# A change to a kernel

A Trainium2 kernel in Tile for eight cores. Each change is traced through the code before it is run; then its result is given, and at the end why.

## The inputs

From the reference program:

~~~python
D_MODEL = 1024
BATCH = 1
SEQ = 128
DEPTH = 2
DEC_BATCH = 1
DEC_SEQ = 256
PAST_LEN = 128
GRID_W = 64
N_ATTN_LAYERS = (DEPTH + 1) // 2
N_FOURIER_LAYERS = DEPTH // 2
HEAD_DIM = 64
ATTN_WIDTH = D_MODEL // 2
N_HEADS = ATTN_WIDTH // HEAD_DIM
N_KV_HEADS = N_HEADS // 4
KV_GROUPS = N_HEADS // N_KV_HEADS
KV_WIDTH = N_KV_HEADS * HEAD_DIM
WINDOW = 128
Q_BLOCK = 128
POOL_WINDOWS = (2, 4, 8, 16)
POOL_GROUPS = len(POOL_WINDOWS)
POOL_WIDTH = D_MODEL // 2
POOL_GROUP_DIM = POOL_WIDTH // POOL_GROUPS
MIX_IN_A = ATTN_WIDTH + 2 * KV_WIDTH + POOL_WIDTH
MIX_OUT_A = ATTN_WIDTH + POOL_WIDTH
FOURIER_GROUPS = 4
FOURIER_WIDTH = D_MODEL
FOURIER_GROUP_DIM = FOURIER_WIDTH // FOURIER_GROUPS
N_EXPERT_GROUPS = 4
EXPERTS_PER_GROUP = 4
N_EXPERTS = N_EXPERT_GROUPS * EXPERTS_PER_GROUP
TOP_K = 2
D_EXPERT = D_MODEL // 2
ROPE_THETA = 10000.0
EPS = 1e-6
NEG = -1e30
kernel_name = "hybrid_dit_window_pool_fourier_hmoe_step"
~~~

The reference program's inputs, by name, type and shape, before any split over the cores:

~~~text
x_prompt: bfloat16 [1, 128, 1024]
x_sample: bfloat16 [1, 256, 1024]
cache_k: bfloat16 [1, 1, 128, 2, 64]
cache_v: bfloat16 [1, 1, 128, 2, 64]
c: bfloat16 [1, 1024]
c_ctx: bfloat16 [1024]
ada_w: bfloat16 [2, 1024, 6144]
ada_b: bfloat16 [2, 6144]
norm_mix: bfloat16 [2, 1024]
norm_ffn: bfloat16 [2, 1024]
a_w_in: bfloat16 [1, 1024, 1280]
a_q_norm: bfloat16 [1, 64]
a_k_norm: bfloat16 [1, 64]
a_sink: bfloat16 [1, 8]
pool_w: bfloat16 [1, 4, 128, 128]
pool_scale: bfloat16 [1, 512]
a_w_out: bfloat16 [1, 1024, 1024]
f_w_in: bfloat16 [1, 1024, 1024]
f_w_out: bfloat16 [1, 1024, 1024]
router_g_w: bfloat16 [2, 1024, 4]
router_g_b: bfloat16 [2, 4]
router_e_w: bfloat16 [2, 1024, 16]
router_e_b: bfloat16 [2, 16]
moe_w1: bfloat16 [2, 16, 1024, 512]
moe_w3: bfloat16 [2, 16, 1024, 512]
moe_w2: bfloat16 [2, 16, 512, 1024]
~~~

## The kernel

This version passes the check below. Lines that stand in the diff are not repeated here, as marked.

~~~python
# ... lines 1 to 4 stand in the diff
from concourse.kernels.custom_comms import mesh
F32 = mybir.dt.float32
BF = mybir.dt.bfloat16
FH = mybir.dt.float16
ALU = mybir.AluOpType
ACT = mybir.ActivationFunctionType
AX = mybir.AxisListType
G8 = [list(range(8))]
EIGHT = ("core_a", "core_b", "hbm")
def input_shard_spec():
    return {
        "c": (None, EIGHT),
        "c_ctx": (EIGHT,),
        "ada_w": (None, EIGHT, None),
        "cache_k": (None, None, None, "core_a", None),
        "cache_v": (None, None, None, "core_a", None),
        "a_sink": (None, EIGHT),
        "pool_w": (None, ("core_a", "core_b"), None, "hbm"),
        "pool_scale": (None, EIGHT),
        "f_w_in": (None, None, ("core_a", "core_b")),
        "moe_w1": (None, EIGHT, None, None),
        "moe_w3": (None, EIGHT, None, None),
        "moe_w2": (None, EIGHT, None, None),
    }
def _constants():
# ... lines 30 to 44 stand in the diff
    rot = np.zeros((128, 128))
    for p in range(128):
        d = p % 64
        pos = (t // 64) if d < 32 else (t % 64)
        i = d % 32
        a = pos * fr[i % 16]
        cos[p], sin[p] = np.cos(a), np.sin(a)
        if i < 16:
            rot[p + 16, p] = -1.0
# ... lines 54 to 60 stand in the diff
            n = np.arange(T)
            lo = np.clip(n - w // 2, 0, T)
            hi = np.clip(n + w // 2, 0, T)
            m = ((n[None, :] >= lo[:, None]) & (n[None, :] < hi[:, None])) / (hi - lo)[:, None]
            return (m - np.eye(T)).T
        ms = mat(256).reshape(2, 128, 256).transpose(1, 0, 2).reshape(128, 512)
        pool.append(np.concatenate([mat(128), ms], 1))
    f["pool"] = np.stack(pool).astype(fh)
    n = np.arange(256)
    an = 2 * np.pi * (np.outer(n, n) % 256) / 256
    cc, sc = np.cos(an) / 16, np.sin(an) / 16
    ch = []
    for h in range(2):
        m = np.concatenate([cc[:, h * 128 : h * 128 + 128], sc[:, h * 128 : h * 128 + 128]], 1)
        ch.append(m.reshape(2, 128, 256).transpose(1, 0, 2).reshape(128, 512))
# ... lines 76 to 98 stand in the diff
        return sb.tile(shape, dt, name=name, tag=tag or name)
    def e_(name, shape, dt=F32, tag=None):
        return scratch[0].tile(shape, dt, name=name, tag=tag or name)
    def w_(name, shape, dt=F32):
        return wp.tile(shape, dt, name=name)
    def bank(shape, dt=F32):
# ... lines 105 to 233 stand in the diff
        P.tensor_copy(e[:, :, 0:16], src[:, :, 0:1].to_broadcast([128, 8, 16]))
        P.tensor_copy(e[:, :, 16:48], src[:, :, 1:2].to_broadcast([128, 8, 32]))
# ... lines 236 to 290 stand in the diff
    vu = e_("vu", [128, 3, 192], FH)
    for i in range(3):
        b = bank([128, 192])
        for k in range(8):
            mm(b[:], h0[:, k, i * 128 : i * 128 + 128], wvu[:, k, :], k == 0, k == 7)
# ... lines 296 to 302 stand in the diff
    mm(pb[:, 128:384], vu[:, 1, 64:192], poolm[:, 128:384], True, False)
    mm(pb[:, 128:384], vu[:, 2, 64:192], poolm[:, 384:640], False, True)
    pooled = e_("pooled", [128, 384], FH)
    S.copy(pooled[:], pb[:])
# ... lines 307 to 313 stand in the diff
        n = 128 if i == 0 else 384
        s = bank([128, n])
        if i == 0:
# ... lines 317 to 323 stand in the diff
        nm = w_("nm", [128, 1])
        V.tensor_scalar(nm[:], m[:], snk[:], -1.0, ALU.max, ALU.mult)
        pe = w_("pe", [128, 384], FH)
        den = w_("den", [128, 1])
        esk = w_("esk", [128, 1])
        S.activation(pe[:, 0:n], s[:], ACT.Exp, bias=nm[:], accum_out=den[:])
        S.activation(esk[:], snk[:], ACT.Exp, bias=nm[:])
# ... lines 331 to 337 stand in the diff
        (V.tensor_copy if i % 2 else S.copy)(pT[:, i, 0:n], b[:, 0:n])
        o = ob[0:64, i * 128 : i * 128 + 128]
        if i == 0:
            mm(o, vu[:, 0, 0:64], pT[:, 0, 0:128])
        else:
            mm(o, vu[:, 1, 0:64], pT[:, i, 0:128], True, False)
# ... lines 344 to 397 stand in the diff
            for r in range(8):
                mm(o[:, j, :], w[:, r, j * 128 : j * 128 + 128], src[:, r, :], r == 0, r == 7)
        return o
    def norm_mod(x, gs, sh, nm, f32=False):
        q = w_("nsq", [128, 8, 48], BF)
        S.activation(q[:], x[:], ACT.Square)
        a = w_("na", [128, 8, 48])
        P.tensor_tensor(a[:], x[:], gs[:], ALU.mult)
        b = bank([128, 48])
# ... lines 407 to 413 stand in the diff
        hf = None
        if f32:
            hf = t_("hf" + nm, [128, 8, 48])
            P.tensor_tensor(hf[:], a[:], sh[:], ALU.add)
        return h16, hf
    def route(l, hf):
        b = bank([48, 20])
        mm(b[:], one1[:], brf[l][:], True, False)
        for k in range(8):
            mm(b[:], hf[:, k, :], wrf[l][:, k, :], False, k == 7)
        L = w_("rL", [48, 20])
        V.tensor_copy(L[:], b[:])
        gm = w_("rgm", [48, 1])
        V.tensor_reduce(gm[:], L[:, 0:4], AX.X, ALU.max)
        ngm = w_("rngm", [48, 1])
        V.tensor_scalar(ngm[:], gm[:], -1.0, None, ALU.mult)
        eg = w_("reg", [48, 4])
        gsum = w_("rgs", [48, 1])
        S.activation(eg[:], L[:, 0:4], ACT.Exp, bias=ngm[:], accum_out=gsum[:])
        pen = w_("rpen", [48, 4])
        V.tensor_scalar(pen[:], L[:, 0:4], gm[:], -1.0, ALU.is_ge, ALU.add)
        lm = w_("rlm", [48, 4, 4])
        V.scalar_tensor_tensor(lm[:], pen[:].unsqueeze(2).to_broadcast([48, 4, 4]), 1e30, L[:, 4:20].rearrange("p (a b) -> p a b", a=4), ALU.mult, ALU.add)
        t8 = w_("rt8", [48, 8])
        lf = lm[:].rearrange("p a b -> p (a b)")
        V.max(t8[:], lf)
        nm1 = w_("rnm", [48, 1])
        V.tensor_scalar(nm1[:], t8[:, 0:1], -1.0, None, ALU.mult)
        e = w_("re", [48, 16])
        S.activation(e[:], lf, ACT.Exp, bias=nm1[:])
        es = w_("res", [48, 16])
        ssum = w_("rss", [48, 1])
        V.scalar_tensor_tensor(es[:], lf, t8[:, 1:2], e[:], ALU.is_ge, ALU.mult, accum_out=ssum[:])
        V.tensor_tensor(ssum[:], ssum[:], gsum[:], ALU.mult)
        V.reciprocal(ssum[:], ssum[:])
# ... lines 449 to 571 stand in the diff
~~~

## The check

Each version is built for the chip and then run in the instruction-level simulator with its race detector on. The run must end, and the outputs must be finite and agree with the reference within bounds. A version can fail by a data race, a semaphore race, a deadlock, NaN or inf, wrong values, a read of memory that it has not written, or a refusal by the build. The simulator fills memory that was never written with NaN and refuses most reads of bytes that still belong to an earlier tile. Tile gives a tile its slot at its first write; tiles of one tag take their slots in the order in which the code first writes them, while other ready work may be reordered; a deadlock over slots is found when the kernel is built.

## Change 1, to the kernel above

~~~diff
--- before.py
+++ after.py
@@ -1,4 +1,5 @@
 import numpy as np
+from contextlib import ExitStack
 import ml_dtypes
 import concourse.bass as bass
 from concourse import mybir
@@ -30,15 +31,13 @@
     f = {}
     bf, fh = ml_dtypes.bfloat16, np.float16
     eye = np.eye(128, dtype=np.float32)
-    f["idb"] = eye.astype(bf)
-    f["idh"] = eye.astype(fh)
     t = np.arange(256)
     band = np.where(np.abs(t[:, None] - t[None, :]) <= 128, 0.0, -1e30)
-    f["band"] = band.reshape(2, 128, 256).transpose(1, 0, 2).astype(bf)
-    blk = np.zeros((128, 128), np.float32)
-    blk[:64, :64] = 1
-    blk[64:, 64:] = 1
-    f["blk"] = blk.astype(bf)
+    band = band.reshape(2, 128, 256).transpose(1, 0, 2).reshape(128, 512)
+    blk2 = np.zeros((128, 2), np.float32)
+    blk2[:64, 0] = 1
+    blk2[64:, 1] = 1
+    f["kb"] = np.concatenate([eye, band, blk2], 1).astype(bf)
     fr = 10000.0 ** (-np.arange(16, dtype=np.float64) / 16)
     cos = np.zeros((128, 256))
     sin = np.zeros((128, 256))
@@ -54,7 +53,9 @@
         else:
             rot[p - 16, p] = 1.0
     f["rope"] = np.stack([cos, sin], 1).astype(np.float32)
-    f["rot"] = rot.astype(np.float32)
+    tri = (np.arange(128)[:, None] < np.arange(128)[None, :]).astype(np.float32)
+    iota = np.tile(1000.0 + np.arange(128), (128, 1))
+    f["kh"] = np.concatenate([eye, tri, iota, rot], 1).astype(fh)
     pool = []
     for w in (2, 4, 8, 16):
         def mat(T):
@@ -76,23 +77,28 @@
     f["chan"] = np.stack(ch).astype(fh)
     a1 = 2 * np.pi * (np.outer(n[:128], n[:128]) % 128) / 128
     r1 = 1 / np.sqrt(128.0)
-    pr = np.concatenate([np.cos(a1) * r1, -np.sin(a1) * r1], 1)
-    sm = np.stack([cc, -sc], 0).reshape(2, 2, 128, 256).transpose(2, 0, 1, 3).reshape(128, 1024)
-    f["dft"] = np.concatenate([pr, sm], 1).astype(fh)
+    tok = np.array([(0, 16 * r + t) if t < 16 else (1, 32 * r + t - 16) for r in range(8) for t in range(48)])
+    D = np.zeros((2, 384, 384))
+    for st, (cm, sm) in enumerate(((np.cos(a1) * r1, np.sin(a1) * r1), (cc, sc))):
+        ix = np.where(tok[:, 0] == st)[0]
+        D[0][np.ix_(ix, ix)] = cm[np.ix_(tok[ix, 1], tok[ix, 1])]
+        D[1][np.ix_(ix, ix)] = -sm[np.ix_(tok[ix, 1], tok[ix, 1])]
+    f["dft"] = D.reshape(2, 3, 128, 384).transpose(2, 1, 0, 3).reshape(128, 2304).astype(fh)
     return f
 def kernel(tc, ins, outs):
     nc = tc.nc
     C = {k: nc.inline_tensor(v, name="cst_" + k) for k, v in _constants().items()}
     pid = nc.sync.partition_id()
-    from contextlib import ExitStack
     with ExitStack() as st:
         sb = st.enter_context(tc.sbuf_pool(name="sb", bufs=1))
         wp = st.enter_context(tc.sbuf_pool(name="wp", bufs=2))
         ps = st.enter_context(tc.psum_pool(name="ps", bufs=8))
+        st.enter_context(tc.manual_schedule(engines={mybir.EngineType.SP}))
         _body(nc, tc, ins, outs, C, pid, sb, wp, ps, st)
 def _body(nc, tc, ins, outs, C, pid, sb, wp, ps, st):
     V, S, P, T = nc.vector, nc.scalar, nc.gpsimd, nc.tensor
     dma = nc.sync.dma_start
+    I32 = mybir.dt.int32
     early_cm = tc.sbuf_pool(name="early", bufs=1)
     scratch = [early_cm.__enter__()]
     def t_(name, shape, dt=F32, tag=None):
@@ -105,129 +111,137 @@
         return ps.tile(shape, dt, name="bk")
     def mm(out, lhsT, rhs, start=True, stop=True):
         T.matmul(out, lhsT, rhs, start=start, stop=stop)
-    def const(name, shape, dt, src=None, al=None):
-        x = (al or t_)(name, shape, dt)
-        s = C[name][:] if src is None else src
-        if len(shape) == 3 and len(s.shape) == 2:
-            s = s.rearrange("p (a b) -> p a b", a=shape[1])
-        dma(out=x[:], in_=s)
-        return x
-    eps = t_("eps", [128, 1])
-    V.memset(eps[:], 1e-6)
-    tl = t_("tl", [128, 1])
-    S.activation(tl[:], eps[:], ACT.Ln)
-    def rsq(out, in_, scale, p=128):
-        S.activation(out, in_, ACT.Ln, scale=scale, bias=eps[0:p, :])
-        S.activation(out, out, ACT.Exp, scale=-0.5)
+    queue = []
+    def bulk(out, in_):
+        i = dma(out=out, in_=in_).ins
+        if len(queue) >= 2:
+            tc.add_manual_dep(i, queue[-2].name, mybir.DependencyInfo(mybir.DependencyClass.Sync, mybir.DependencyReason.DATA), reason="pace")
+        queue.append(i)
+    def bcast(out, in_, **kw):
+        with tc.collective(replica_groups=G8, shared_outs=[out], sems=1) as cc:
+            (sem,) = cc.sems
+            cc.remote_dma_broadcast_einops(out, in_, remote_sem=sem, **kw)
+            cc.wait_inc(sem, 16, acquire=[out])
+    def rsq(out, in_, scale, shape):
+        m = w_("rq_m", shape)
+        y = out
+        u = w_("rq_u", shape)
+        V.tensor_scalar(m[:], in_, scale, 1e-6, ALU.mult, ALU.add)
+        V.tensor_scalar(y.bitcast(I32), m[:].bitcast(I32), 1, None, ALU.logical_shift_right)
+        V.tensor_scalar(y.bitcast(I32), y.bitcast(I32), -1, 0x5F3759DF, ALU.mult, ALU.add)
+        for _ in range(2):
+            V.tensor_tensor(u[:], y, y, ALU.mult)
+            V.scalar_tensor_tensor(u[:], u[:], -0.5, m[:], ALU.mult, ALU.mult)
+            V.scalar_tensor_tensor(y, u[:], 1.5, y, ALU.add, ALU.mult)
     cT = t_("cT", [128, 2], BF)
     dma(out=cT[:, 0:1], in_=ins["c_ctx"][:].rearrange("(p a) -> p a", a=1))
     dma(out=cT[:, 1:2], in_=ins["c"][0].rearrange("(p a) -> p a", a=1))
     ada = {}
-    def load_ada(l, i):
-        ada[l, i] = t_("ada%d%d" % (l, i), [128, 3072], BF, ("w1_10", "w3_10")[i])
-        if l == 0 and i == 0:
-            dma(out=ada[l, i][:, 0:2048], in_=ins["ada_w"][l, :, 0:2048])
-        else:
-            dma(out=ada[l, i][:], in_=ins["ada_w"][l, :, i * 3072 : i * 3072 + 3072])
-    load_ada(0, 0)
+    ada[0, 0] = t_("ada00", [128, 3072], BF, "w1_10")
+    ada[0, 1] = t_("ada01", [128, 3072], BF, "w3_10")
+    dma(out=ada[0, 0][:, 0:2048], in_=ins["ada_w"][0, :, 0:2048])
     xt = e_("xt", [128, 3, 1024], BF)
     dma(out=xt[:, 0, :], in_=ins["x_prompt"][0])
-    dma(out=xt[:, 1:3, :], in_=ins["x_sample"][0].rearrange("(a p) d -> p a d", p=128))
+    xs = ins["x_sample"][0].rearrange("(a p) d -> p a d", p=128)
+    dma(out=xt[:, 1, :], in_=xs[:, 0])
+    dma(out=xt[:, 2, :], in_=xs[:, 1])
+    kh = t_("kh", [128, 512], FH)
+    dma(out=kh[:], in_=C["kh"][:])
+    idh, tri, iota, rot = (kh[:, 128 * i : 128 * i + 128] for i in range(4))
     rows = e_("rows", [128, 128], BF)
     dma(out=rows[0:96, :], in_=ins["ada_b"].rearrange("l (c p) -> (l c) p", p=128))
     dma(out=rows[96:112, :], in_=ins["norm_mix"].rearrange("l (c p) -> (l c) p", p=128))
     dma(out=rows[112:128, :], in_=ins["norm_ffn"].rearrange("l (c p) -> (l c) p", p=128))
-    idb = const("idb", [128, 128], BF)
-    idh = const("idh", [128, 128], FH)
+    kb = t_("kb", [128, 642], BF)
+    dma(out=kb[:], in_=C["kb"][:])
+    idb, band, blk2 = kb[:, 0:128], kb[:, 128:640].rearrange("p (a b) -> p a b", a=2), kb[:, 640:642]
     win = ins["a_w_in"][0].rearrange("(k p) n -> p k n", p=128)
     wqk = e_("wqk", [128, 8, 128], BF)
     wvu = e_("wvu", [128, 8, 192], BF)
     wkv = e_("wkv", [128, 8, 256], BF)
-    dma(out=wqk[:, :, 0:64], in_=win[:, :, bass.ds(pid * 64, 64)])
-    dma(out=wqk[:, :, 64:128], in_=win[:, :, bass.ds((pid // 4) * 64 + 512, 64)])
-    dma(out=wvu[:, :, 0:64], in_=win[:, :, bass.ds((pid // 4) * 64 + 640, 64)])
-    dma(out=wvu[:, :, 64:192], in_=win[:, :, bass.ds((pid // 2) * 128 + 768, 128)])
+    bulk(wqk[:, :, 0:64], win[:, :, bass.ds(pid * 64, 64)])
+    bulk(wqk[:, :, 64:128], win[:, :, bass.ds((pid // 4) * 64 + 512, 64)])
+    bulk(wvu[:, :, 0:64], win[:, :, bass.ds((pid // 4) * 64 + 640, 64)])
+    bulk(wvu[:, :, 64:192], win[:, :, bass.ds((pid // 2) * 128 + 768, 128)])
+    xo = e_("xo", [48, 1024], BF)
+    dma(out=xo[0:16, :], in_=ins["x_prompt"][0, bass.ds(pid * 16, 16), :])
+    dma(out=xo[16:48, :], in_=ins["x_sample"][0, bass.ds(pid * 32, 32), :])
     gq = t_("gq", [128, 1], BF)
     dma(out=gq[0:64, :], in_=ins["a_q_norm"][0].rearrange("(p a) -> p a", a=1))
     dma(out=gq[64:128, :], in_=ins["a_k_norm"][0].rearrange("(p a) -> p a", a=1))
-    rope = const("rope", [128, 2, 256], F32, al=e_)
-    rot = const("rot", [128, 128], F32, al=e_)
-    blk = const("blk", [128, 128], BF, al=e_)
-    band = const("band", [128, 2, 256], BF, al=e_)
+    rope = e_("rope", [128, 2, 256])
+    dma(out=rope[:], in_=C["rope"][:])
     sink = t_("sink", [128, 1], BF)
     dma(out=sink[:], in_=ins["a_sink"][0:1, 0:1].to_broadcast([128, 1]))
     ckv = e_("ckv", [128, 2, 64], BF)
     dma(out=ckv[:, 0, :], in_=ins["cache_k"][0, 0, :, 0, :])
     dma(out=ckv[:, 1, :], in_=ins["cache_v"][0, 0, :, 0, :])
-    poolm = const("pool", [128, 640], FH, C["pool"][bass.ds(pid // 2, 1)].rearrange("a p n -> (a p) n"), al=e_)
+    poolm = e_("poolm", [128, 640], FH)
+    dma(out=poolm[:], in_=C["pool"][bass.ds(pid // 2, 1)].rearrange("a p n -> (a p) n"))
     pw = e_("pw", [128, 64], BF)
     dma(out=pw[:], in_=ins["pool_w"][0, 0])
     osc = t_("osc", [128, 1], BF)
     V.memset(osc[0:64, :], 1.0)
     dma(out=osc[64:128, :], in_=ins["pool_scale"][0].rearrange("(p a) -> p a", a=1))
-    dma(out=ada[0, 0][:, 2048:3072], in_=ins["ada_w"][0, :, 2048:3072])
-    load_ada(0, 1)
-    xo = e_("xo", [48, 1024], BF)
-    dma(out=xo[0:16, :], in_=ins["x_prompt"][0, bass.ds(pid * 16, 16), :])
-    dma(out=xo[16:48, :], in_=ins["x_sample"][0, bass.ds(pid * 32, 32), :])
+    bulk(ada[0, 0][:, 2048:3072], ins["ada_w"][0, :, 2048:3072])
+    for i in range(2):
+        bulk(ada[0, 1][:, 1536 * i : 1536 * i + 1536], ins["ada_w"][0, :, 3072 + 1536 * i : 4608 + 1536 * i])
+    bulk(wkv[:], win[:, :, 512:768])
+    kg = e_("kg", [128, 64], BF)
+    dma(out=kg[:], in_=ins["a_k_norm"][0:1, :].to_broadcast([128, 64]))
     wout = t_("wout", [128, 8, 1024], BF)
-    dma(out=wout[0:64], in_=ins["a_w_out"][0, 0:512].rearrange("(r p) n -> p r n", p=64))
-    dma(out=wout[64:128], in_=ins["a_w_out"][0, 512:1024].rearrange("(r p) n -> p r n", p=64))
+    for i in range(2):
+        for h in range(2):
+            bulk(wout[64 * i : 64 * i + 64, 4 * h : 4 * h + 4], ins["a_w_out"][0, 512 * i + 256 * h : 512 * i + 256 * h + 256].rearrange("(r p) n -> p r n", p=64))
     wr = [t_("wr%d" % l, [128, 8, 20], BF) for l in range(2)]
     br = [t_("br%d" % l, [1, 20], BF) for l in range(2)]
-    for l in range(2):
-        dma(out=wr[l][:, :, 0:4], in_=ins["router_g_w"][l].rearrange("(k p) n -> p k n", p=128))
-        dma(out=wr[l][:, :, 4:20], in_=ins["router_e_w"][l].rearrange("(k p) n -> p k n", p=128))
+    def load_router(l):
+        bulk(wr[l][:, :, 0:4], ins["router_g_w"][l].rearrange("(k p) n -> p k n", p=128))
+        bulk(wr[l][:, :, 4:20], ins["router_e_w"][l].rearrange("(k p) n -> p k n", p=128))
         dma(out=br[l][:, 0:4], in_=ins["router_g_b"][l : l + 1])
         dma(out=br[l][:, 4:20], in_=ins["router_e_b"][l : l + 1])
+    load_router(0)
     W1, W3, W2 = {}, {}, {}
-    def load_moe(l):
-        for e in range(2):
-            g = "%d%d" % ((0, 0) if (l, e) == (1, 1) else (l, e))
-            W1[l, e] = t_("w1_%d%d" % (l, e), [128, 8, 512], BF, "w1_" + g)
-            W3[l, e] = t_("w3_%d%d" % (l, e), [128, 8, 512], BF, "w3_" + g)
-            W2[l, e] = t_("w2_%d%d" % (l, e), [128, 4, 1024], BF, "w2_" + g)
-            for W, nm in ((W1, "moe_w1"), (W3, "moe_w3")):
-                for h in range(2):
-                    dma(out=W[l, e][:, 4 * h : 4 * h + 4, :], in_=ins[nm][l, e, 512 * h : 512 * h + 512].rearrange("(k p) n -> p k n", p=128))
+    def load_moe(l, e):
+        g = "%d%d" % ((0, 0) if (l, e) == (1, 1) else (l, e))
+        W1[l, e] = t_("w1_%d%d" % (l, e), [128, 8, 512], BF, "w1_" + g)
+        W3[l, e] = t_("w3_%d%d" % (l, e), [128, 8, 512], BF, "w3_" + g)
+        W2[l, e] = t_("w2_%d%d" % (l, e), [128, 4, 1024], BF, "w2_" + g)
+        for W, nm in ((W1, "moe_w1"), (W3, "moe_w3")):
             for h in range(2):
-                dma(out=W2[l, e][:, 2 * h : 2 * h + 2, :], in_=ins["moe_w2"][l, e, 256 * h : 256 * h + 256].rearrange("(k p) n -> p k n", p=128))
-    load_moe(0)
-    dma(out=wkv[:], in_=win[:, :, 512:768])
-    kg = e_("kg", [128, 64], BF)
-    dma(out=kg[:], in_=ins["a_k_norm"][0:1, :].to_broadcast([128, 64]))
+                bulk(W[l, e][:, 4 * h : 4 * h + 4, :], ins[nm][l, e, 512 * h : 512 * h + 512].rearrange("(k p) n -> p k n", p=128))
+        for h in range(2):
+            bulk(W2[l, e][:, 2 * h : 2 * h + 2, :], ins["moe_w2"][l, e, 256 * h : 256 * h + 256].rearrange("(k p) n -> p k n", p=128))
+    load_moe(0, 0)
+    load_moe(0, 1)
     sl = t_("sl", [128, 2])
-    sc = t_("sc", [128, 2, 2], FH)
-    S.activation(sl[:], cT[:], ACT.Exp, scale=-1.0)
-    V.tensor_scalar(sl[:], sl[:], 1.0, None, ALU.add)
-    V.reciprocal(sl[:], sl[:])
-    V.tensor_tensor(sl[:], sl[:], cT[:], ALU.mult)
-    V.tensor_copy(sc[:, 0, :], sl[:])
-    V.tensor_tensor(sc[:, 1, :], sl[:], sc[:, 0, :], ALU.subtract)
-    rps = bank([128, 128], BF)
-    T.transpose(rps[:], rows[:], idb[:])
+    th0 = t_("th0", [128, 2])
+    sc = t_("sc", [128, 4], FH)
+    S.activation(th0[:], cT[:], ACT.Tanh, scale=0.5)
+    V.tensor_scalar(sl[:], cT[:], 0.5, None, ALU.mult)
+    V.scalar_tensor_tensor(sl[:], th0[:], 1.0, sl[:], ALU.add, ALU.mult)
+    V.tensor_copy(sc[:, 0:2], sl[:])
+    V.tensor_tensor(sc[:, 2:4], sl[:], sc[:, 0:2], ALU.subtract)
+    M = [t_("M%d" % l, [128, 48, 2]) for l in range(2)]
     rowT = t_("rowT", [128, 128])
-    S.copy(rowT[:], rps[:])
-    M = [t_("M%d" % l, [128, 48, 2]) for l in range(2)]
     def mods(l, c0, n, tag):
-        a = bank([128, n, 2])
+        a = bank([128, n, 4])
         for i in range(n):
             q = (c0 + i) % 24
             w = ada[l, (c0 + i) // 24][:, q * 128 : q * 128 + 128]
-            mm(a[:, i, :], w, sc[:, 0, :], True, False)
-            mm(a[:, i, :], w, sc[:, 1, :], False, True)
-        snd = t_("ms" + tag, [128, n * 2])
+            mm(a[:, i, :], w, sc[:])
+        lo = t_("ml" + tag, [128, n, 2])
+        snd = t_("ms" + tag, [128, n, 2])
         rcv = t_("mr" + tag, [128, 8, n * 2])
-        V.tensor_copy(snd[:], a[:].rearrange("p n c -> p (n c)"))
-        mesh.tile_mesh_allgather_device(tc, rcv[:], snd[:], "R p f -> S p R f", replica_groups=G8)
+        S.copy(lo[:], a[:, :, 2:4])
+        V.tensor_tensor(snd[:], a[:, :, 0:2], lo[:], ALU.add)
+        bcast(rcv[:], snd[:].rearrange("p n c -> p (n c)"), repeat="R p f -> S p R f")
         m = M[l][:, c0 : c0 + n, :]
         V.tensor_reduce(m.rearrange("p n c -> p (n c)"), rcv[:].rearrange("p r f -> p f r"), AX.X, ALU.add)
         V.tensor_tensor(m, m, rowT[:, 48 * l + c0 : 48 * l + c0 + n].unsqueeze(2).to_broadcast([128, n, 2]), ALU.add)
-    def gs_of(l, v, row0, mul, nm):
+    def gs_of(l, v, row0, nm):
         g = t_(nm, [128, 8, 2])
         V.scalar_tensor_tensor(g[:], M[l][:, v * 8 : v * 8 + 8, :], 1.0, rowT[:, row0 : row0 + 8].unsqueeze(2).to_broadcast([128, 8, 2]), ALU.add, ALU.mult)
-        if mul != 1.0:
-            V.tensor_scalar(g[:], g[:], mul, None, ALU.mult)
         return g
     def expand(src, nm):
         e = t_(nm, [128, 8, 48])
@@ -236,55 +250,64 @@
         return e
     ssx = t_("ssx", [128, 3])
     junk = e_("junk", [128, 1024], BF, "h0")
+    junk2 = e_("junk2", [128, 1024], BF)
     rsx = t_("rsx", [128, 3])
     xn = e_("xn", [128, 3, 1024], FH)
     xnT = e_("xnT", [128, 8, 384], FH)
     for i in range(3):
-        S.activation(junk[:], xt[:, i, :], ACT.Square, accum_out=ssx[:, i : i + 1])
-        rsq(rsx[:, i : i + 1], ssx[:, i : i + 1], 1.0 / 1024)
+        if i == 1:
+            V.scalar_tensor_tensor(junk2[:], xt[:, i, :], 1.0, xt[:, i, :], ALU.mult, ALU.mult, accum_out=ssx[:, i : i + 1])
+        else:
+            S.activation(junk[:], xt[:, i, :], ACT.Square, accum_out=ssx[:, i : i + 1])
+    rsq(rsx[:], ssx[:], 1.0 / 1024, [128, 3])
+    for i in range(3):
         V.tensor_scalar(xn[:, i, :], xt[:, i, :], rsx[:, i : i + 1], None, ALU.mult)
+    rps = bank([128, 128], BF)
+    T.transpose(rps[:], rows[:], idb)
+    S.copy(rowT[:], rps[:])
+    mods(0, 0, 16, "a")
     for k in range(8):
         b = bank([128, 384], FH)
         for i in range(3):
-            T.transpose(b[:, i * 128 : i * 128 + 128], xn[:, i, k * 128 : k * 128 + 128], idh[:])
+            T.transpose(b[:, i * 128 : i * 128 + 128], xn[:, i, k * 128 : k * 128 + 128], idh)
         (S.copy if k % 2 else V.tensor_copy)(xnT[:, k, :], b[:])
-    xT = t_("xT", [128, 8, 48])
-    b = bank([128, 8, 48], BF)
-    for k in range(8):
-        T.transpose(b[:, k, :], xo[:, k * 128 : k * 128 + 128], idb[0:48, 0:48])
-    S.copy(xT[:], b[:])
-    mods(0, 0, 16, "a")
-    gs0 = gs_of(0, 1, 96, 1.0, "gs0")
+    gs0 = gs_of(0, 1, 96, "gs0")
     h0 = e_("h0", [128, 8, 384], FH)
     for k in range(8):
         V.tensor_scalar(h0[:, k, 0:128], xnT[:, k, 0:128], gs0[:, k, 0:1], M[0][:, k, 0:1], ALU.mult, ALU.add)
         V.tensor_scalar(h0[:, k, 128:384], xnT[:, k, 128:384], gs0[:, k, 1:2], M[0][:, k, 1:2], ALU.mult, ALU.add)
+    idf = t_("idf", [128, 128])
+    P.tensor_copy(idf[:], idh)
     gf = t_("gf", [128, 1])
-    V.tensor_scalar(gf[0:64, :], gq[0:64, :], 0.125, None, ALU.mult)
-    V.tensor_copy(gf[64:128, :], gq[64:128, :])
-    cosg = e_("cosg", [128, 256])
-    rotg = e_("rotg", [128, 128], FH)
-    V.tensor_scalar(cosg[:], rope[:, 0, :], gf[:], None, ALU.mult)
-    V.tensor_scalar(rotg[:], rot[:], gf[:], None, ALU.mult)
+    P.tensor_scalar(gf[0:64, :], gq[0:64, :], 0.125, None, ALU.mult)
+    P.tensor_copy(gf[64:128, :], gq[64:128, :])
     z = bank([128, 384])
     for k in range(8):
         mm(z[:], wqk[:, k, :], h0[:, k, :], k == 0, k == 7)
     sq = e_("sq", [128, 384], BF)
     S.activation(sq[:], z[:], ACT.Square)
-    ss = bank([128, 384])
-    mm(ss[:], blk[:], sq[:])
-    rz = e_("rz", [128, 384])
-    rsq(rz[:], ss[:], 1.0 / 64)
+    zg = e_("zg", [128, 384])
+    V.tensor_scalar(zg[:], z[:], gf[:], None, ALU.mult)
+    ss = bank([128, 3, 2])
+    for i in range(3):
+        mm(ss[:, i, :], sq[:, i * 128 : i * 128 + 128], blk2)
+    rz = e_("rz", [128, 3, 2])
+    rsq(rz[:], ss[:], 1.0 / 64, [128, 3, 2])
+    rzx = e_("rzx", [128, 3, 2, 64])
+    V.tensor_copy(rzx[:], rz[:].unsqueeze(3).to_broadcast([128, 3, 2, 64]))
+    rzb = bank([128, 384])
+    for i in range(3):
+        mm(rzb[:, i * 128 : i * 128 + 128], rzx[:, i].rearrange("p a b -> p (a b)"), idf[:])
     zn = e_("zn", [128, 384], FH)
-    V.tensor_tensor(zn[:], z[:], rz[:], ALU.mult)
+    V.tensor_tensor(zn[:], zg[:], rzb[:], ALU.mult)
     rp = bank([128, 256])
-    mm(rp[:], rotg[:], zn[:, 128:384])
+    mm(rp[:], rot, zn[:, 128:384])
     qkp = e_("qkp", [64, 2, 384], FH)
-    V.tensor_scalar(qkp[:, 0, 0:128], zn[0:64, 0:128], gf[0:64, :], None, ALU.mult)
-    V.tensor_scalar(qkp[:, 1, 0:128], zn[64:128, 0:128], gf[64:128, :], None, ALU.mult)
+    V.tensor_copy(qkp[:, 0, 0:128], zn[0:64, 0:128])
+    V.tensor_copy(qkp[:, 1, 0:128], zn[64:128, 0:128])
     t1 = e_("t1", [128, 256])
     t2 = e_("t2", [128, 256])
-    V.tensor_tensor(t1[:], zn[:, 128:384], cosg[:], ALU.mult)
+    P.tensor_tensor(t1[:], zn[:, 128:384], rope[:, 0, :], ALU.mult)
     V.tensor_tensor(t2[:], rp[:], rope[:, 1, :], ALU.mult)
     V.tensor_tensor(qkp[:, 0, 128:384], t1[0:64], t2[0:64], ALU.add)
     V.tensor_tensor(qkp[:, 1, 128:384], t1[64:128], t2[64:128], ALU.add)
@@ -296,7 +319,7 @@
         S.copy(vu[:, i, :], b[:])
     ckT = e_("ckT", [64, 128], BF)
     b = bank([64, 128], BF)
-    T.transpose(b[:], ckv[:, 0, :], idb[:])
+    T.transpose(b[:], ckv[:, 0, :], idb)
     S.copy(ckT[:], b[:])
     pb = bank([128, 384])
     mm(pb[:, 0:128], vu[:, 0, 64:192], poolm[:, 0:128])
@@ -307,7 +330,7 @@
     ob = bank([128, 384])
     mm(ob[64:128, :], pw[:], pooled[:])
     snk = t_("snk", [128, 1])
-    V.tensor_copy(snk[:], sink[:])
+    P.tensor_copy(snk[:], sink[:])
     pT = e_("pT", [128, 3, 384], FH)
     for i in range(3):
         q = qkp[:, 0, i * 128 : i * 128 + 128]
@@ -317,7 +340,7 @@
             mm(s[:], q, qkp[:, 1, 0:128])
         else:
             mm(s[:, 0:256], q, qkp[:, 1, 128:384], True, False)
-            mm(s[:, 0:256], idb[:], band[:, i - 1, :], False, True)
+            mm(s[:, 0:256], idb, band[:, i - 1, :], False, True)
             mm(s[:, 256:384], q, ckT[:])
         m = w_("m", [128, 1])
         V.tensor_reduce(m[:], s[:], AX.X, ALU.max)
@@ -331,7 +354,7 @@
         V.tensor_tensor(den[:], den[:], esk[:], ALU.add)
         V.reciprocal(den[:], den[:])
         dg = w_("dg", [128, 128], FH)
-        V.tensor_scalar(dg[:], idh[:], den[:], None, ALU.mult)
+        V.tensor_scalar(dg[:], idh, den[:], None, ALU.mult)
         b = bank([128, 384])
         for j in range(n // 128):
             mm(b[:, j * 128 : j * 128 + 128], pe[:, j * 128 : j * 128 + 128], dg[:])
@@ -344,54 +367,59 @@
             mm(o, vu[:, 2, 0:64], pT[:, i, 128:256], False, False)
             mm(o, ckv[:, 1, :], pT[:, i, 256:384], False, True)
     oscf = t_("oscf", [128, 1])
-    V.tensor_copy(oscf[:], osc[:])
+    P.tensor_copy(oscf[:], osc[:])
     osend = e_("osend", [128, 8, 48], FH)
     V.tensor_scalar(osend[:, :, 0:16], ob[:, 0:128].rearrange("p (s t) -> p s t", s=8), oscf[:], None, ALU.mult)
     V.tensor_scalar(osend[:, :, 16:48], ob[:, 128:384].rearrange("p (s t) -> p s t", s=8), oscf[:], None, ALU.mult)
     orecv = t_("orecv", [128, 8, 48], FH)
     mesh.tile_mesh_alltoall_device(tc, orecv[:], osend[:], replica_groups=G8)
     mods(0, 16, 32, "b")
+    xT = t_("xT", [128, 8, 48])
+    b = bank([128, 8, 48], BF)
+    for k in range(8):
+        T.transpose(b[:, k, :], xo[:, k * 128 : k * 128 + 128], idb[0:48, 0:48])
+    S.copy(xT[:], b[:])
     gate = [None, None]
     GS, SH, G5 = [None, None], [None, None], [None, None]
     def late_mods(l):
         gate[l] = expand(M[l][:, 16:24, :], "gate%d" % l)
-        GS[l] = expand(gs_of(l, 4, 112 + 8 * l, 1.0, "gsf%d" % l), "GS%d" % l)
+        GS[l] = expand(gs_of(l, 4, 112 + 8 * l, "gsf%d" % l), "GS%d" % l)
         SH[l] = expand(M[l][:, 24:32, :], "SH%d" % l)
         G5[l] = expand(M[l][:, 40:48, :], "G5%d" % l)
     late_mods(0)
     kvb = bank([128, 256])
     for k in range(8):
         mm(kvb[:], h0[:, k, 0:128], wkv[:, k, :], k == 0, k == 7)
-    ko = e_("ko", [128, 2, 64], BF)
-    vo = e_("vo", [128, 2, 64], BF)
+    ko = t_("ko", [128, 2, 64], BF)
+    vo = t_("vo", [128, 2, 64], BF)
     kss = t_("kss", [128, 2])
+    krs = t_("krs", [128, 2])
     kj = e_("kj", [128, 64])
     kn = e_("kn", [128, 2, 64])
     S.copy(vo[:].rearrange("p a b -> p (a b)"), kvb[:, 128:256])
     for a in range(2):
         S.activation(kj[:], kvb[:, 64 * a : 64 * a + 64], ACT.Square, accum_out=kss[:, a : a + 1])
-    rsq(kss[:], kss[:], 1.0 / 64)
+    rsq(krs[:], kss[:], 1.0 / 64, [128, 2])
     for a in range(2):
-        V.tensor_scalar(kn[:, a, :], kvb[:, 64 * a : 64 * a + 64], kss[:, a : a + 1], None, ALU.mult)
+        V.tensor_scalar(kn[:, a, :], kvb[:, 64 * a : 64 * a + 64], krs[:, a : a + 1], None, ALU.mult)
         V.tensor_tensor(ko[:, a, :], kn[:, a, :], kg[:], ALU.mult)
-    dma(out=outs[2][0, 0], in_=ko[:])
-    dma(out=outs[3][0, 0], in_=vo[:])
     early_cm.__exit__(None, None, None)
     scratch[0] = st.enter_context(tc.sbuf_pool(name="late", bufs=1, reuse_waits="tile"))
     ones = t_("ones", [128, 128], BF)
-    V.memset(ones[:], 1.0)
-    onesh = t_("onesh", [48, 128], FH)
-    V.memset(onesh[:], 1.0)
+    P.memset(ones[:], 1.0)
+    onesh = t_("onesh", [128, 128], FH)
+    P.memset(onesh[:], 1.0)
     one1 = t_("one1", [1, 48])
-    V.memset(one1[:], 1.0)
+    P.memset(one1[:], 1.0)
     wrf, brf = [], []
-    for l in range(2):
+    def router_prep(l):
         a = t_("wrf%d" % l, [128, 8, 20])
-        V.tensor_copy(a[:], wr[l][:])
+        P.tensor_copy(a[:], wr[l][:])
         c = t_("brf%d" % l, [1, 20])
-        V.tensor_copy(c[:], br[l][:])
+        P.tensor_copy(c[:], br[l][:])
         wrf.append(a)
         brf.append(c)
+    router_prep(0)
     def proj(src, w):
         o = bank([128, 8, 48])
         for j in range(8):
@@ -407,7 +435,7 @@
         for k in range(8):
             mm(b[:], ones[:], q[:, k, :], k == 0, k == 7)
         r = w_("nr", [128, 48])
-        rsq(r[:], b[:], 1.0 / 1024)
+        rsq(r[:], b[:], 1.0 / 1024, [128, 48])
         V.tensor_tensor(a[:], a[:], r[:].unsqueeze(1).to_broadcast([128, 8, 48]), ALU.mult)
         h16 = t_("h16" + nm, [128, 8, 48], FH)
         V.tensor_tensor(h16[:], a[:], sh[:], ALU.add)
@@ -449,123 +477,192 @@
         comb = w_("rcomb", [48, 16])
         V.tensor_scalar(comb[:], es[:], ssum[:], None, ALU.mult)
         return comb
-    def moe(l, h16, hf):
-        hall = e_("hall", [128, 8, 8, 48], FH)
-        mesh.tile_mesh_allgather_device(tc, hall[:].rearrange("p r k t -> p r (k t)"), h16[:].rearrange("p k t -> p (k t)"), "R p f -> S p R f", replica_groups=G8)
+    def moe(l, h16, hf, hook=None):
+        hn = e_("hn", [128, 3, 1024], FH)
+        hs = w_("hs", [48, 1024], FH)
+        b = bank([48, 1024], FH)
+        for k in range(8):
+            T.transpose(b[:, k * 128 : k * 128 + 128], h16[:, k, :], idh)
+        V.tensor_copy(hs[:, 0:512], b[:, 0:512])
+        S.copy(hs[:, 512:1024], b[:, 512:1024])
+        bcast(hn[:], hs[:], repeat="R (j p) f -> S (R p) j f", sizes={"p": 16})
         comb = route(l, hf)
-        D = w_("rD", [48, 16, 48], FH)
-        V.tensor_tensor(D[:], comb[:].unsqueeze(2).to_broadcast([48, 16, 48]), idh[0:48, 0:48].unsqueeze(1).to_broadcast([48, 16, 48]), ALU.mult)
-        cs = e_("rcs", [128, 8, 96], FH)
-        for hh in range(2):
-            b = bank([128, 384])
-            mm(b[:], onesh[:], D[:, 8 * hh : 8 * hh + 8, :].rearrange("p a b -> p (a b)"))
-            V.tensor_copy(cs[:, 4 * hh : 4 * hh + 4, :].rearrange("p a b -> p (a b)"), b[:])
-        cr = e_("rcr", [128, 8, 96], FH)
-        mesh.tile_mesh_alltoall_device(tc, cr[:], cs[:], replica_groups=G8)
-        acts = []
-        for e in range(2):
-            a = e_("act%d" % e, [128, 4, 384], FH)
-            acts.append(a)
-            cb = cr[:, :, 48 * e : 48 * e + 48]
-            for f in range(4):
-                p1 = bank([128, 8, 48])
-                p3 = bank([128, 8, 48])
-                for W, p in ((W1, p1), (W3, p3)):
-                    for k in range(8):
-                        mm(p[:], W[l, e][:, k, f * 128 : f * 128 + 128], hall[:, :, k, :], k == 0, k == 7)
-                th = w_("th", [128, 8, 48])
-                S.activation(th[:], p1[:], ACT.Exp, scale=-1.0)
-                u = w_("u", [128, 8, 48])
-                P.tensor_scalar(th[:], th[:], 1.0, None, ALU.add)
-                V.reciprocal(th[:], th[:])
-                V.tensor_tensor(u[:], p1[:], th[:], ALU.mult)
-                u2 = w_("u2", [128, 8, 48])
-                P.tensor_tensor(u2[:], u[:], cb, ALU.mult)
-                V.tensor_tensor(a[:, f, :].rearrange("p (r t) -> p r t", r=8), u2[:], p3[:], ALU.mult)
-        ys = e_("ys", [128, 8, 8, 48], FH)
-        yr = e_("yr", [128, 8, 8, 48], FH)
-        for j in range(8):
-            b = bank([128, 384])
+        cr = e_("cr", [128, 6])
+        bcast(cr[:].rearrange("p (j e) -> p j e", j=3), comb[:], rearrange="R (j p) (S e) -> S (R p) j e", sizes={"p": 16, "e": 2})
+        if hook:
+            hook()
+        mask = w_("mask", [128, 6], FH)
+        V.tensor_scalar(mask[:], cr[:], 0.0, None, ALU.is_gt)
+        ch = w_("ch", [128, 6])
+        P.tensor_scalar(ch[:], cr[:], 0.5, None, ALU.mult)
+        rk = bank([128, 8])
+        mm(rk[:, 0:6], tri, mask[:], True, False)
+        mm(rk[:, 2:6], onesh[:], mask[:, 0:4], False, False)
+        mm(rk[:, 4:6], onesh[:], mask[:, 0:2], False, True)
+        for j in range(3):
+            mm(rk[:, 6:8], onesh[:], mask[:, 2 * j : 2 * j + 2], j == 0, j == 2)
+        pos = w_("pos", [128, 6])
+        V.scalar_tensor_tensor(pos[:], mask[:], 1000.0, rk[:, 0:6], ALU.mult, ALU.add)
+        cnt = w_("cnt", [128, 1], I32)
+        V.tensor_reduce(cnt[:], rk[:, 6:8], AX.X, ALU.max)
+        G = e_("G", [128, 3, 2, 128], FH)
+        Gw = e_("Gw", [128, 3, 2, 128], FH)
+        GT = e_("GT", [128, 2, 384], FH)
+        hsel = e_("hsel", [128, 8, 256], FH)
+        acts = [e_("act%d" % e, [128, 4, 128], FH) for e in range(2)]
+        y = e_("y", [128, 2, 1024], FH)
+        ysb = e_("ys", [128, 2, 8, 4, 48], FH)
+        ys = [ysb[:, i] for i in range(2)]
+        yrb = e_("yr", [128, 2, 8, 4, 48], FH)
+        yr = [yrb[:, i] for i in range(2)]
+        def experts(rnd):
+            for j in range(3):
+                for e in range(2):
+                    c = 2 * j + e
+                    V.tensor_scalar(G[:, j, e, :], iota, pos[:, c : c + 1], None, ALU.is_equal)
+            for kk in range(4):
+                b = bank([128, 2, 256])
+                for k2 in range(2):
+                    k = 2 * kk + k2
+                    for j in range(3):
+                        mm(b[:, k2, :], hn[:, j, k * 128 : k * 128 + 128], G[:, j].rearrange("p a b -> p (a b)"), j == 0, j == 2)
+                (V.tensor_copy if kk % 2 else S.copy)(hsel[:, 2 * kk : 2 * kk + 2, :], b[:])
+            for j in range(3):
+                for e in range(2):
+                    c = 2 * j + e
+                    V.tensor_scalar(Gw[:, j, e, :], iota, pos[:, c : c + 1], ch[:, c : c + 1], ALU.is_equal, ALU.mult)
             for e in range(2):
+                p1 = [bank([128, 2, 128]) for _ in range(2)]
+                p3 = [bank([128, 2, 128]) for _ in range(2)]
                 for f in range(4):
-                    mm(b[:], W2[l, e][:, f, j * 128 : j * 128 + 128], acts[e][:, f, :], e + f == 0, e + f == 4)
-            (V.tensor_copy if j % 2 else S.copy)(ys[:, :, j, :], b[:].rearrange("p (r t) -> p r t", r=8))
-        mesh.tile_mesh_alltoall_device(tc, yr[:].rearrange("p r k t -> p r (k t)"), ys[:].rearrange("p r k t -> p r (k t)"), replica_groups=G8)
-        y = bank([128, 8, 48])
-        for r in range(8):
-            mm(y[:], idh[:], yr[:, r], r == 0, r == 7)
-        return y
+                    for W, p in ((W1, p1), (W3, p3)):
+                        for k in range(8):
+                            mm(p[f // 2][:, f % 2, :], W[l, e][:, k, f * 128 : f * 128 + 128], hsel[:, k, e * 128 : e * 128 + 128], k == 0, k == 7)
+                for h in range(2):
+                    th = w_("th", [128, 2, 128])
+                    S.activation(th[:], p1[h][:], ACT.Tanh, scale=0.5)
+                    u = w_("u", [128, 2, 128])
+                    V.scalar_tensor_tensor(u[:], th[:], 1.0, p1[h][:], ALU.add, ALU.mult)
+                    V.tensor_tensor(acts[e][:, 2 * h : 2 * h + 2, :], u[:], p3[h][:], ALU.mult)
+                b = bank([128, 3, 128], FH)
+                for j in range(3):
+                    T.transpose(b[:, j, :], Gw[:, j, e, :], idh)
+                S.copy(GT[:, e, :].rearrange("s (r j p) -> s r j p", r=8, j=3), b[:].rearrange("s j (r p) -> s r j p", r=8))
+            for e in range(2):
+                for h in range(2):
+                    b = bank([128, 512])
+                    for f in range(4):
+                        mm(b[:], acts[e][:, f, :], W2[l, e][:, f, 512 * h : 512 * h + 512], f == 0, f == 3)
+                    (V.tensor_copy if h else S.copy)(y[:, e, 512 * h : 512 * h + 512], b[:])
+            for k in range(8):
+                b = bank([128, 384])
+                for e in range(2):
+                    mm(b[:], y[:, e, k * 128 : k * 128 + 128], GT[:, e, :], e == 0, e == 1)
+                o = ys[k // 4][:, :, k % 4, :]
+                bb = b[:].rearrange("p (r t) -> p r t", r=8)
+                if rnd:
+                    V.tensor_tensor(o, bb, o, ALU.add)
+                else:
+                    (V.tensor_copy if k % 2 else S.copy)(o, bb)
+        n_max = nc.values_load(cnt[0:1, 0:1], min_val=0, max_val=384)
+        experts(0)
+        with tc.If(n_max > 128):
+            for rnd in (1, 2):
+                V.tensor_scalar(pos[:], pos[:], -128.0, None, ALU.add)
+                experts(rnd)
+        for i in range(2):
+            bcast(yr[i].rearrange("p r k t -> p r (k t)"), ys[i].rearrange("p r k t -> p r (k t)"), rearrange="R p S f -> S p R f")
+        out = []
+        for i in range(2):
+            o = bank([128, 4, 48])
+            for r in range(8):
+                mm(o[:], idh, yr[i][:, r], r == 0, r == 7)
+            out.append(o)
+        return out
     def resid(x, p, g, nm, dt=F32):
-        t = w_("rs", [128, 8, 48])
-        V.tensor_tensor(t[:], p[:], g[:], ALU.mult)
         o = t_("x" + nm, [128, 8, 48], dt)
-        V.tensor_tensor(o[:], t[:], x[:], ALU.add)
+        n = 8 // len(p)
+        for i, pp in enumerate(p):
+            t = w_("rs", [128, n, 48])
+            s = slice(n * i, n * i + n)
+            V.tensor_tensor(t[:], pp[:], g[:, s, :], ALU.mult)
+            V.tensor_tensor(o[:, s, :], t[:], x[:, s, :], ALU.add)
         return o
-    x1 = resid(xT, proj(orecv, wout), gate[0], "1")
+    x1 = resid(xT, [proj(orecv, wout)], gate[0], "1")
     h16, hf = norm_mod(x1, GS[0], SH[0], "a", True)
-    load_ada(1, 0)
-    load_ada(1, 1)
-    mods(1, 0, 48, "c")
-    late_mods(1)
-    GSm = expand(gs_of(1, 1, 104, 1.0, "gsm"), "GSm")
-    SHm = expand(M[1][:, 0:8, :], "SHm")
-    chan = const("chan", [128, 2, 256], FH, C["chan"][bass.ds(pid % 2, 1)].rearrange("a p n -> (a p) n"), al=e_)
-    dft = const("dft", [128, 1280], FH, al=e_)
+    for i in range(2):
+        ada[1, i] = t_("ada1%d" % i, [128, 3072], BF, ("w1_10", "w3_10")[i])
+        for h in range(2):
+            bulk(ada[1, i][:, 1536 * h : 1536 * h + 1536], ins["ada_w"][1, :, 3072 * i + 1536 * h : 3072 * i + 1536 * h + 1536])
+    chan = e_("chan", [128, 2, 256], FH)
+    dma(out=chan[:], in_=C["chan"][bass.ds(pid % 2, 1)].rearrange("a p (c n) -> (a p) c n", c=2))
+    dft = e_("dft", [128, 3, 2, 384], FH)
+    bulk(dft[:].rearrange("p a b n -> p (a b n)"), C["dft"][:])
     fwi = e_("fwi", [128, 8, 256], BF)
-    dma(out=fwi[:], in_=ins["f_w_in"][0].rearrange("(k p) n -> p k n", p=128))
-    fT = e_("fT", [128, 2, 1024], BF)
-    AB = e_("AB", [128, 8, 256], FH)
+    bulk(fwi[:], ins["f_w_in"][0].rearrange("(k p) n -> p k n", p=128))
+    load_router(1)
+    L1 = {}
+    def layer1_prep():
+        mods(1, 0, 48, "c")
+        late_mods(1)
+        L1["GS"] = expand(gs_of(1, 1, 104, "gsm"), "GSm")
+        L1["SH"] = expand(M[1][:, 0:8, :], "SHm")
+        router_prep(1)
+        fT = e_("fT", [128, 2, 1024], BF, "y")
+        AB = L1["AB"] = e_("AB", [128, 8, 256], FH)
+        for k in range(8):
+            b = bank([128, 2, 128], BF)
+            for c in range(2):
+                T.transpose(b[:, c, :], fwi[:, k, c * 128 : c * 128 + 128], idb)
+            V.tensor_copy(fT[:, :, k * 128 : k * 128 + 128], b[:])
+        for k in range(8):
+            b = bank([128, 256])
+            for c in range(2):
+                mm(b[:], fT[:, c, k * 128 : k * 128 + 128], chan[:, c, :], c == 0, c == 1)
+            S.copy(AB[:, k, :], b[:])
+    y = moe(0, h16, hf, layer1_prep)
+    load_moe(1, 0)
+    fwo = t_("fwo", [128, 8, 1024], BF, "wout")
+    for h in range(4):
+        bulk(fwo[:, 2 * h : 2 * h + 2], ins["f_w_out"][0, 256 * h : 256 * h + 256].rearrange("(r p) n -> p r n", p=128))
+    load_moe(1, 1)
+    AB = L1["AB"]
+    x2 = resid(x1, y, G5[0], "2")
+    h16, _ = norm_mod(x2, L1["GS"], L1["SH"], "b")
+    hm = e_("hn", [128, 8, 8, 48], FH)
+    bcast(hm[:].rearrange("p r k t -> p r (k t)"), h16[:].rearrange("p k t -> p (k t)"), repeat="R p f -> S p R f")
+    hc = e_("hc", [128, 8, 384], FH, "ys")
+    for k in range(4):
+        V.tensor_copy(hc[:, 2 * k : 2 * k + 2].rearrange("p k (r t) -> p k r t", r=8), hm[:, :, 2 * k : 2 * k + 2].rearrange("p r k t -> p k r t"))
+    PQ = e_("PQ", [128, 3, 256], FH)
+    pq = [bank([128, 256]) for _ in range(3)]
     for k in range(8):
-        b = bank([128, 2, 128], BF)
+        for i in range(3):
+            mm(pq[i][:], hc[:, k, i * 128 : i * 128 + 128], AB[:, k, :], k == 0, k == 7)
+    for i in range(3):
+        (V.tensor_copy if i % 2 else S.copy)(PQ[:, i, :], pq[i][:])
+    fb = bank([128, 384])
+    for i in range(3):
         for c in range(2):
-            T.transpose(b[:, c, :], fwi[:, k, c * 128 : c * 128 + 128], idb[:])
-        V.tensor_copy(fT[:, :, k * 128 : k * 128 + 128], b[:])
-    for k in range(8):
-        b = bank([128, 256])
-        for c in range(2):
-            mm(b[:], fT[:, c, k * 128 : k * 128 + 128], chan[:, c, :], c == 0, c == 1)
-        S.copy(AB[:, k, :], b[:])
-    y = moe(0, h16, hf)
-    load_moe(1)
-    fwo = t_("fwo", [128, 8, 1024], BF, "wout")
-    dma(out=fwo[:], in_=ins["f_w_out"][0].rearrange("(r p) n -> p r n", p=128))
-    x2 = resid(x1, y, G5[0], "2")
-    h16, _ = norm_mod(x2, GSm, SHm, "b")
-    hm = e_("hall", [128, 8, 8, 48], FH)
-    mesh.tile_mesh_allgather_device(tc, hm[:].rearrange("p r k t -> p r (k t)"), h16[:].rearrange("p k t -> p (k t)"), "R p f -> S p R f", replica_groups=G8)
-    hc = e_("hc", [128, 8, 384], FH)
-    for r in range(8):
-        e = V if r % 2 else P
-        e.tensor_copy(hc[:, :, r * 16 : r * 16 + 16], hm[:, r, :, 0:16])
-        e.tensor_copy(hc[:, :, 128 + r * 32 : 160 + r * 32], hm[:, r, :, 16:48])
-    PQ = e_("PQ", [128, 3, 256], FH)
-    for i in range(3):
-        b = bank([128, 256])
-        for k in range(8):
-            mm(b[:], hc[:, k, i * 128 : i * 128 + 128], AB[:, k, :], k == 0, k == 7)
-        (V.tensor_copy if i % 2 else S.copy)(PQ[:, i, :], b[:])
-    fb = bank([128, 384])
-    mm(fb[:, 0:128], PQ[:, 0, 0:128], dft[:, 0:128], True, False)
-    mm(fb[:, 0:128], PQ[:, 0, 128:256], dft[:, 128:256], False, True)
-    for n, (c, kt) in enumerate(((0, 0), (1, 0), (0, 1), (1, 1))):
-        o = 256 + c * 512 + kt * 256
-        mm(fb[:, 128:384], PQ[:, 1 + kt, c * 128 : c * 128 + 128], dft[:, o : o + 256], n == 0, n == 3)
+            mm(fb[:], PQ[:, i, c * 128 : c * 128 + 128], dft[:, i, c, :], i + c == 0, i + c == 3)
     fsend = e_("fsend", [128, 8, 48], FH)
-    V.tensor_copy(fsend[:, :, 0:16], fb[:, 0:128].rearrange("p (s t) -> p s t", s=8))
-    S.copy(fsend[:, :, 16:48], fb[:, 128:384].rearrange("p (s t) -> p s t", s=8))
+    V.tensor_copy(fsend[:].rearrange("p r t -> p (r t)"), fb[:])
     frecv = t_("frecv", [128, 8, 48], FH)
     mesh.tile_mesh_alltoall_device(tc, frecv[:], fsend[:], replica_groups=G8)
-    x3 = resid(x2, proj(frecv, fwo), gate[1], "3")
+    x3 = resid(x2, [proj(frecv, fwo)], gate[1], "3")
     h16, hf = norm_mod(x3, GS[1], SH[1], "c", True)
     y = moe(1, h16, hf)
+    dma(out=outs[2][0, 0], in_=ko[:])
+    dma(out=outs[3][0, 0], in_=vo[:])
     x4 = resid(x3, y, G5[1], "4", BF)
-    b = bank([48, 1024], BF)
-    for k in range(8):
-        T.transpose(b[:, k * 128 : k * 128 + 128], x4[:, k, :], idb[:])
     fin = e_("fin", [48, 1024], BF)
-    V.tensor_copy(fin[:, 0:512], b[:, 0:512])
-    S.copy(fin[:, 512:1024], b[:, 512:1024])
-    fall = t_("fall", [48, 8, 1024], BF, "wout")
-    mesh.tile_mesh_allgather_device(tc, fall[:], fin[:], "R p f -> S p R f", replica_groups=G8)
-    dma(out=outs[0][0].rearrange("(r t) d -> t r d", r=8), in_=fall[0:16])
-    dma(out=outs[1][0].rearrange("(r t) d -> t r d", r=8), in_=fall[16:48])
+    for h in range(2):
+        b = bank([48, 512], BF)
+        for k in range(4):
+            T.transpose(b[:, k * 128 : k * 128 + 128], x4[:, 4 * h + k, :], idb)
+        (S.copy if h else V.tensor_copy)(fin[:, 512 * h : 512 * h + 512], b[:])
+    fall = e_("fall", [128, 3, 1024], BF, "yr")
+    bcast(fall[:], fin[:], repeat="R (j p) f -> S (R p) j f", sizes={"p": 16})
+    dma(out=outs[0][0], in_=fall[:, 0])
+    for R in range(8):
+        dma(out=outs[1][0, 32 * R : 32 * R + 32].rearrange("(j p) d -> p j d", p=16), in_=fall[16 * R : 16 * R + 16, 1:3])
~~~

### Trace

1. Hunks in order.
- Constants: `kb` [128,642] packs the identity and `band` with the new `blk2`, `kh` [128,512] packs the identity and `rot` with the new `tri` and `iota`; `dft` becomes 2304 columns in (r t) token order.
- Scheduling: SP gets `manual_schedule`; `bulk` adds a Sync edge from the second-last bulk DMA.
- Helpers: `bcast` (one semaphore, `wait_inc(sem, 16)`); `rsq` by shift and Newton steps on DVE.
- Loads: reordered and split.
- `mods`: bank [128,n,4], `ml`/`ms`/`mr` tiles.
- QK norm: `zg`, `ss` [128,3,2], `rzx`, `idf`, `rzb`.
- `ko`, `vo` move to pool `sb`; their stores go to the end.
- `moe`: tokens selected by `G`, up to three rounds, two under `tc.If`; `ys`, `yr` halved by k.
- Layer 1 preparation becomes a hook; tags `y`, `hn`, `ys`, `yr` gain second users.
- Fourier, `resid` over a list of banks, output through `fall`.

2. New names. `kh` is filled by one DMA before `idh, tri, iota, rot` are sliced. `kb` gives 128+512+2 = 642 columns, and the band view is 128:640. `idf` is copied from `idh` by Pool before the `rzb` matmuls. `onesh` is now [128,128], memset before any `moe`. `eps`, `blk`, `rotg` and `cosg` have no printed reader left.

3. `rsq`. Is the magic number safe? The Trainium skill's VectorE page says integer arithmetic goes through fp32 and is exact only below 2^24. `-1, 0x5F3759DF, ALU.mult, ALU.add` therefore rounds by up to about 64 or 128 units in a 23-bit mantissa, a relative seed error near 1e-5, against the seed's own 3%. Two Newton steps leave about 5e-6. The shift is a raw-bit operation on int32 views. `y*(1.5 - 0.5*m*y*y)` is what the three lines form. PSUM `in_` is read once, as the sole tensor input. The values hold.

4. `mods`. `sc` columns 0:2 are the high part and 2:4 the residue. One matmul gives both; `S.copy(lo...)` moves one to SBUF, so the add has one PSUM input. n=48 gives 192 fp32, within a bank. The sender's row is n*2 and `rcv` is [128,8,n*2], reduced over r. This agrees with the old sum.

5. QK norm. `mm(ss[:, i, :], sq[...], blk2)` gives token rows, two sums each. `rzx` repeats each 64 times; `mm(rzb, rzx[:, i], idf)` transposes to channel rows, fp32 with fp32. `zg*rzb` has one PSUM input. Gain is applied before `rot`, equal to the old row-scaled `rotg`, since the contraction row is the source channel. `qkp[:, :, 0:128]` is now a plain copy because `zn` already carries `gf`. Consistent.

6. Token order. `hn` takes "R (j p) f -> S (R p) j f": partition 16R+p, block j holds local token 16j+p. `cr` uses the same map with experts "(S e)", so core S gets experts 2S and 2S+1, as W1 is sharded. Rank: `tri[k,m]=k<m` counts earlier partitions; columns 2:6 add `mask[:, 0:4]`, columns 4:6 add `mask[:, 0:2]`. Block 0 gets none, block 1 one, block 2 both.

7. Bits in bank `rk`. The first matmul has start and covers 0:6; the next two add where bits are set. Then `mm(rk[:, 6:8], ..., j == 0, ...)` clears the bank's bits. The PSUM page says only bits are cleared, data stays; columns 0:6 get no later add, and 6:8 overwrites then adds twice. Sound. The same holds for `b[:, k2, :]` and `p[f // 2][:, f % 2, :]`, whose groups run one after another.

8. Selection. Masked `pos` = 1000+rank, unmasked at most 384; `iota` 1000..1127 is exact in fp16. Round 0 takes ranks 0..127, round 1 (after -128) 128..255, round 2 256..383; earlier ranks fall below 1000. `cnt` at most 384, matching `max_val=384`. `ch`=0.5*comb repays `(tanh+1)*p1`, which is twice silu. Round 0 writes all of `ys`, later rounds add. `GT` is written as (r j p), equal to (r t) with t=16j+p. If the branch is taken on one core only, no collective stands inside it, so peers do not diverge.

9. Slots. Banks: four for p1 and p3, plus transposes, out of 8; the three `pq` banks are open together, then `fb`. Tag `y`: `fT` is written and read in the hook, before `y` of layer 0. Tag `hn`: hn, hm, hn. Tag `ys`: ysb, `hc`, ysb; `hc` comes after both `yr` broadcasts. Tag `yr`: yrb twice, then `fall` after the last sums. Tag `w1_10`: ada00, ada10, then W1[1,0], whose DMA stands after the hook's `mods`. `fwo` follows `proj` on `wout`. SP's program order and the pacing edges point backwards only, so no cycle is visible.

10. Space, with 32-byte rounding. Early: 56224. Late: 51488. `wp`: 10400*2 = 20800. `sb`: nine weight tags 73728, `wout` 16384, the ten expanded tiles 15360, the rest 29792, total 135264. Sum with early: 212288. The SBUF page gives about 208 KiB usable. Does it fit? By about 500 bytes, unless the collective helpers take SBUF; the old version's sum was 211712. Tight, but within.

11. Fourier. `D` places cos and -sin by stream with `tok`; 384 = 8*48 in (r t). `hc` is rearranged to (r t), `PQ` blocks i carry 128 of those, `dft[:, i, c, :]` matches. `fsend` splits as (r t). `resid` with two banks uses n=4 slices of `g` and `x`. Closed.

12. Outputs. `fall[:, 0]` partition 16R+p is prompt token 16R+p. For each R, `fall[16R:16R+16, 1:3]` goes to rows 32R+16(j-1)+p. Right.

13. `bcast`. All eight cores write into each `out`, then `cc.wait_inc(sem, 16, acquire=[out])`. Does 16 mean all eight arrived? The share that each sender adds lies in the library, which is not printed; two per sender would make sixteen. The DMA page says only a full count means landed; the Trainium skill does not give this call's count. `shared_outs` covers reuse of `hn` and `yr` by peers. This stays open.

14. Weighing. No certain fault was met. Remaining risks are the broadcast count, the branch together with manual SP order, and the margin of about 500 bytes. The riskiest new access is the peers' write into reused `hn` and `yr` memory, closed on the printed lines by `shared_outs=[out]` and `acquire=[out]`. The forecast is a pass.

Verdict before the run: it passes the check (chance of passing: 69 in 100).

### Result

The version passed the check.

## Why change 1 passed

A near version read memory that it had not written, or went out of bounds:

~~~text
concourse.bass_interp.WorkerFailure: Worker process crashed during simulation: 1 (exit code 1), 6 (exit code 1), 8 (exit code 1)
Worker 1 raised RuntimeError: Attempt to read data for sbuf tensor rowT_202 (id: 41) accessed memory that's uninitialized
(The other workers' errors are in this exception's `raised`, and on stderr.)
~~~

From that version to this one:

~~~diff
--- before.py
+++ after.py
@@ -263,8 +263,8 @@
     for i in range(3):
         V.tensor_scalar(xn[:, i, :], xt[:, i, :], rsx[:, i : i + 1], None, ALU.mult)
-    mods(0, 0, 16, "a")
     rps = bank([128, 128], BF)
     T.transpose(rps[:], rows[:], idb)
     S.copy(rowT[:], rps[:])
+    mods(0, 0, 16, "a")
     for k in range(8):
         b = bank([128, 384], FH)
~~~

The place that the near version breaks is the bias add that closes `mods`: `V.tensor_tensor(m, m, rowT[:, 48 * l + c0 : 48 * l + c0 + n]...)`. The call `mods(0, 0, 16, "a")` reads `rowT[:, 0:16]`. The only writer of `rowT` is `S.copy(rowT[:], rps[:])`. The change moved that copy from before the definition of `mods` to after the `xn` loop, but kept it and its transpose ahead of the call. The scalar copy is therefore recorded as an earlier write, and the vector add on another engine is made to follow it.

The near version calls `mods` first and differs in nothing else. There the add is recorded before any write of `rowT`, so no producer exists to hold it, and the later copy can only be ordered after the read. The message names `rowT_202` as read while "uninitialized". The message does not name the reading instruction; it is this add, since no other read of `rowT` stands before the copy there: `gs_of` and the other calls of `mods` come after it.

The deciding rule, from the code and the message: a read follows only writes that stand earlier in the code. On a chip the early add would take whatever those bytes held (not run).

The trace in hindsight. The forecast was right. The decisive access was missed: step 4 follows `mods` as far as the reduction over r and stops before the add of `rowT`; step 2 checks new names but not this moved write. Recounted, step 10 stands: 135264 + 20800 + 56224 = 212288, which leaves about 500 bytes; the old sum is 211712. Step 13 rested on an unprinted count: each of eight senders adds 2 to the receiver's semaphore, so 16 is full, as that step guessed. `cc.wait_inc` holds no engine; `acquire=[out]` holds this core's later accesses. Step 14 leans on `shared_outs=[out]`, whose working is not printed. The pass settles the build's space and the broadcast count in the simulator only.

To carry over. When a change moves a tile's only write or a helper call in a Tile kernel, list every tile that the helper reads through its closure and check that each write stands before the first call that reads that tile.
